# A change to a kernel

A Trainium2 kernel in raw Bass. Each change is traced through the code before it is run; then its result is given, and at the end why.

## The inputs

From the reference program:

~~~python
D_MODEL = 1024
BATCH = 1
SEQ = 256
DEPTH = 1
MEM_LEN = 256
ROPE_THETA = 500000.0
EPS = 1e-6
NEG = -1e30
Q_BLOCK = 128
N_BRANCH = 3
BRANCH_WIDTH = 512
A_HEADS = 8
A_HEAD_DIM = 64
A_ROT = A_HEAD_DIM // 4
IDX_HEADS = 8
IDX_DIM = 64
IDX_ROT = IDX_DIM // 4
TOPK_MAX = 256
B_HEADS = 8
B_NOPE = 64
B_ROPE = 32
B_VDIM = 64
B_QK = B_NOPE + B_ROPE
B_Q_RANK = 384
B_KV_RANK = 256
M_HEADS = 4
M_HEAD_DIM = 128
SPLITS = (
    A_HEADS * A_HEAD_DIM,
    A_HEADS * A_HEAD_DIM,
    A_HEADS * A_HEAD_DIM,
    IDX_HEADS * IDX_DIM,
    IDX_DIM,
    IDX_HEADS,
    BRANCH_WIDTH,
    B_Q_RANK,
    B_KV_RANK,
    B_ROPE,
    BRANCH_WIDTH,
    M_HEADS * M_HEAD_DIM,
    BRANCH_WIDTH,
    N_BRANCH * D_MODEL,
)
D_IN = (4 * A_HEADS * A_HEAD_DIM + IDX_DIM + IDX_HEADS + BRANCH_WIDTH
        + B_Q_RANK + B_KV_RANK + B_ROPE + BRANCH_WIDTH
        + M_HEADS * M_HEAD_DIM + BRANCH_WIDTH + N_BRANCH * D_MODEL)
CHUNK = 64
DA_HEADS = 4
DA_QK_DIM = D_MODEL // 16
def setup_inputs(seed=0):
    out = dict(first_inputs(seed))
    for name, value in second_inputs(seed + 1).items():
        if name != "x":
            out[name + "_2"] = value
    return out
def setup_inputs(seed=0):
    import zlib
    import numpy as np
    out = dict(_drawn_inputs(seed))
    spreads = {}
    factors = {'g_qn_a': 4.446,
     'g_kn_a': 7.616,
     'g_cq': 5.809,
     'g_ckv': 5.054,
     'g_qn_b': 5.232,
     'g_kn_b': 5.168,
     'g_mem': 8.0,
     'g_qn_m': 6.777,
     'g_kn_m': 7.871,
     'da_out_norm_2': 2.77,
     'norm_cross_2': 8.0,
     'norm_mem_2': 4.029,
     'cross_q_norm_2': 8.0,
     'cross_k_norm_2': 5.317,
     'b_group_2': 28.64,
     'b_expert_2': 29.377,
     'gla_out_norm_2': 4.15,
     'norm_ffn_2': 8.0}
    for name, (base, spread) in spreads.items():
        noise = np.random.default_rng([zlib.crc32(name.encode()), seed]).standard_normal(out[name].shape)
        drawn = base * np.exp(spread * noise) if base else spread * noise
        out[name] = __import__('jax').numpy.asarray(drawn.astype(out[name].dtype))
    for name, factor in factors.items():
        out[name] = (out[name] * factor).astype(out[name].dtype)
    return out
~~~

## The kernel

This version passes the check below. Parts that the changes do not touch are left out, as marked.

~~~python
import math
from contextlib import ExitStack
import numpy as np
import concourse.bass as bass
from concourse import mybir
F32 = mybir.dt.float32
I32 = mybir.dt.int32
U32 = mybir.dt.uint32
ALU = mybir.AluOpType
ACT = mybir.ActivationFunctionType
AX_X = mybir.AxisListType.X
P = 128
D = 1024
S = 256
TT = S // P
KD = D // P
# ... lines 17 to 34 left out
GC_NORM, GC_MEM, GC_MIX, GC_CROSS, GC_MEM2, GC_FFN, GC_CQ, GC_CKV, GC_GATEB, GC_N = 0, 8, 16, 24, 32, 40, 48, 51, 53, 55
GB_A, GB_B, GB_M, GB_DA, GB_DAO, GB_GLAO, GB_X, GB_ROUTE, GB_LAM, GB_N = 0, 128, 320, 576, 704, 832, 960, 1472, 1508, 1764
def two_block_layer(nc, A, out):
    ctx = ExitStack()
    with ctx:
# ... lines 40 to 45 left out
        X = sb("X", TT * D)
        XT = sb("XT", KD * S)
        R1 = sb("R1", TT * D)
        R2 = sb("R2", KD * S)
# ... lines 50 to 52 left out
        ZT = sb("ZT", 3072)
        SQ = sb("SQ", 2048)
# ... lines 55 to 62 left out
        before = sb("before", P)
# ... lines 64 to 69 left out
        GB = sb("GB", GB_N)
# ... lines 71 to 77 left out
        SM, EX = SME[:, 0:1024], SME[:, 1024:2048]
# ... lines 79 to 83 left out
        RS = sb("RS", 32)
        SMALL = sb("SMALL", 80)
# ... lines 86 to 91 left out
        X3, R1v, R3v = v2(X), v2(R1), v2(R3)
        ZTv = v2(ZT)
        XT3, R2T = kt(XT[:, :], KD), kt(R2[:, :], KD)
# ... lines 95 to 164 left out
        rows_squared = sem("rows_squared")
        rows_normed = sem("rows_normed")
        heads_normed = sem("heads_normed")
# ... lines 168 to 277 left out
        def slot_of(name):
            c = chunk_at[name]
            width = chunks[c][1]
            k = SLOT // width
            return slots[c % RING][:, 0:k * width].rearrange("p (k n) -> p k n", k=k)
        acc_no, aux_no, aux_uses, last_job = {}, {}, [0] * 4, {}
        def wait_full(eng, key):
            if key in acc_no:
                n = acc_no[key]
                eng.wait_ge(acc_full[n % 2], n // 2 + 1)
                return ACC[n % 2]
            b, n = aux_no[key]
            eng.wait_ge(aux_full[b], n + 1)
            return AUX[b]
        def wait_drained(eng, key):
            if key in acc_no:
                n = acc_no[key]
                eng.wait_ge(acc_free[n % 2], n // 2 + 1)
            else:
                b, n = aux_no[key]
                eng.wait_ge(aux_free[b], n + 1)
        def free_sem(key):
            return acc_free[acc_no[key] % 2] if key in acc_no else aux_free[aux_no[key][0]]
# ... lines 301 to 308 left out
        first_unit, n_units = {}, 0
# ... lines 310 to 358 left out
        def _(pe):
            def acc(key):
                n = len(acc_no)
                acc_no[key] = n
                if n >= 2:
                    pe.wait_ge(acc_free[n % 2], n // 2)
                return ACC[n % 2], acc_full[n % 2]
            def aux(b, key):
                n = aux_uses[b]
                aux_uses[b] += 1
                aux_no[key] = (b, n)
                if n:
                    pe.wait_ge(aux_free[b], n)
                return AUX[b], aux_full[b]
            def wait_chunk(name):
                c = chunk_at[name]
                pe.wait_ge(slot_landed[c % RING], landed_value[c])
            def project(name, lhs, k=KD, a=0, width=512, key=None, between=None):
                wait_chunk(name)
                bank, full = acc(key or name)
                w = slot_of(name)
                for t in range(TT):
                    if t and between:
                        between()
                    for i in range(k):
                        mm = nc.tensor.matmul(bank[:, t * 512:t * 512 + width], lhs[:, i, t * P:(t + 1) * P],
                                              w[:, i, a:a + width], start=(i == 0), stop=(i == k - 1))
                mm.then_inc(full, 1)
                last_job[name] = key or name
            def project_t(name, rhs, tiles=4, m=P, between=None):
                wait_chunk(name)
                bank, full = acc(name)
                w = slot_of(name)
                for j in range(tiles):
                    if j == 2 and between:
                        between()
                    for i in range(KD):
                        mm = nc.tensor.matmul(bank[0:m, j * S:(j + 1) * S], w[:, i, j * P:j * P + m],
# ... lines 397 to 414 stand in the diff
                score, value, dims = branches[name]
                U = len(units[name])
                for s in range(a, U + 3 if b is None else b):
                    if s < U:
                        u = first_unit[name] + s
                        t, h = units[name][s]
                        nk = keys_of(t)
                        bank, full = aux(SB0 + u % 2, ("S", u))
                        for i in range(2):
                            mm = score(bank[:, i * nk:(i + 1) * nk], t, h, i, nk)
                        mm.then_inc(full, 1)
                    if 2 <= s < U + 2:
                        u = first_unit[name] + s - 2
                        t, h = units[name][s - 2]
                        nk = keys_of(t)
                        pe.wait_ge(normed, u + 1)
                        bank, full = aux(TB, ("T", u))
                        e = blocks(u, nk)
                        heads = 1 if name == "DA" else 2
                        for j in range(nk // P):
                            for i in range(heads):
                                mm = nc.tensor.transpose(bank[:, (j * heads + i) * P:(j * heads + i + 1) * P],
                                                         e[:, i, j * P:(j + 1) * P], ident[:, :])
                        mm.then_inc(full, 1)
                    if s >= 3:
                        u = first_unit[name] + s - 3
                        t, h = units[name][s - 3]
                        nk = keys_of(t)
                        wait_drained(pe, ("T", u))
                        bank, full = aux(OB, ("O", u))
                        p = buf(PT, u)
                        for d in range(dims):
                            for j in range(nk // P):
                                first, last = j == 0, j == nk // P - 1
                                if name == "DA":
                                    mm = nc.tensor.matmul(bank[:, 0:P], p[:, j * P:(j + 1) * P], value(j, h, d),
                                                          start=first, stop=last)
                                else:
                                    mm = nc.tensor.matmul(bank[:, d * 256:(d + 1) * 256], value(j, h, d),
                                                          p[:, j * 256:(j + 1) * 256], start=first, stop=last)
                        mm.then_inc(full, 1)
# ... lines 456 to 475 left out
            bank, full = aux(3, "gains")
            nc.tensor.transpose(bank[:, 0:GC_N], GR[:, :], ident[0:GC_N, 0:GC_N]).then_inc(full, 1)
# ... lines 478 to 505 left out
            for n in range(8):
                t, h = n // 4, n % 4
                nk = keys_of(t)
                bank, full = aux(n % 4, ("dots", n))
# ... lines 510 to 512 left out
                mm.then_inc(full, 1)
# ... lines 514 to 543 left out
            def end_b():
                attend("B", 8)
                pe.wait_ge(heads_normed, 5)
# ... lines 547 to 557 left out
            wait_drained(pe, ("O", first_unit["A"] + 7))
# ... lines 559 to 562 left out
            for n in (1, 2):
                project(f"gate{n}0", XT3)
                project(f"gate{n}1", XT3)
                wait_drained(pe, ("O", first_unit["ABM"[n]] + len(units["ABM"[n]]) - 1))
# ... lines 567 to 583 left out
            bank, full = acc("gate_z")
# ... lines 585 to 587 left out
            mm.then_inc(full, 1)
# ... lines 589 to 592 left out
            pe.wait_ge(heads_normed, 6)
# ... lines 594 to 598 left out
            for t in range(TT):
                bank, full = acc(("intra", t))
# ... lines 601 to 606 left out
                mm.then_inc(full, 1)
            bank, full = aux(3, "kend")
# ... lines 609 to 612 left out
            mm.then_inc(full, 1)
# ... lines 614 to 616 left out
            for c in range(3):
                bank, full = aux(c, ("state", c))
# ... lines 619 to 621 left out
                mm.then_inc(full, 1)
            project("dv", XT3)
            wait_drained(pe, ("intra", 1))
            wait_drained(pe, ("state", 2))
            for t in range(TT):
                bank, full = aux(3, ("gla", t))
                for h in range(4):
                    o = bank[:, h * P:(h + 1) * P]
                    nc.tensor.matmul(o, ATT[:, t, h, :], GV[:, t, h * P:(h + 1) * P], start=True, stop=False,
                                     skip_group_check=True)
                    for c in range(2):
                        if 2 * t + c:
                            mm = nc.tensor.matmul(bank[64 * c:64 * c + 64, h * P:(h + 1) * P],
                                                  QLZ[:, h, t * P + 64 * c:t * P + 64 * c + 64],
                                                  ST[:, 2 * t + c - 1, h // 2, :], start=False, stop=(c == 1),
                                                  skip_group_check=True)
                mm.then_inc(full, 1)
# ... lines 639 to 642 left out
            attend("DA", 0, 2)
            project("ckv2", R2T)
            attend("DA", 2, 8)
            def end_da():
                attend("DA", 8)
                pe.wait_ge(mix_ready, 1)
                for t in range(TT):
                    turn(2 * t + 1, ("mix", t, 1))
            project("ckv3", R2T, between=end_da)
            pe.wait_ge(heads_normed, 8)
# ... lines 653 to 694 stand in the diff
            mm.then_inc(full, 1)
            pe.wait_ge(route_ready, 1)
            bank, full = aux(1, "ranks")
            nc.tensor.matmul(bank[:, 0:32], before[:, :], R_sel[:, 0, :], start=True, stop=True)
            nc.tensor.matmul(bank[:, 32:64], before[:, :], R_sel[:, 1, :], start=True, stop=False)
# ... lines 700 to 707 stand in the diff
                                          start=True, stop=False, skip_group_check=True)
            mm.then_inc(moe_picks_turned, 1)
            def gather():
                for h in range(2):
                    for t in range(TT):
                        mm = nc.tensor.matmul(AUX[h][:, :], M_pick[:, t, :], ZTv[:, t, h * 512:(h + 1) * 512],
                                              start=(t == 0), stop=(t == TT - 1))
                mm.then_inc(moe_gathered, 1)
            def turn_input():
                for j in range(KD):
# ... lines 718 to 721 left out
            wait_drained(pe, "router")
# ... lines 723 to 726 left out
            with pe.Fori(0, PAIRS) as i:
# ... lines 728 to 730 left out
                for k in range(KD):
                    for e in range(2):
                        mm = nc.tensor.matmul(AUX[2][64 * e:64 * e + 64, :], M_xt[:, k, 64 * e:64 * e + 64],
                                              m_slot[e][:, k, :], start=(k == 0), stop=(k == KD - 1))
# ... lines 735 to 737 left out
                for k in range(KD):
                    for e in range(2):
                        mm = nc.tensor.matmul(AUX[3][64 * e:64 * e + 64, :], M_xt[:, k, 64 * e:64 * e + 64],
                                              m_slot[2 + e][:, k, :], start=(k == 0), stop=(k == KD - 1))
# ... lines 742 to 764 left out
                for t in range(TT):
                    for h in range(2):
                        mm = nc.tensor.matmul(ACC[t][:, h * 512:(h + 1) * 512], M_place[:, t * P:(t + 1) * P],
                                              M_o[:, h * 512:(h + 1) * 512], start=False, stop=False,
                                              skip_group_check=True)
# ... lines 770 to 772 left out
            with pe.If(fullest > CAP):
                pe.wait_ge(moe_input, PAIRS + 1)
                with pe.Fori(0, N_EXPERTS) as e:
                    for s in range(3):
                        pe.wait_ge(all_landed[s], e * 16 + 16)
                    for t in range(TT):
# ... lines 779 to 790 left out
                        for k in range(4):
                            for h in range(2):
                                mm = nc.tensor.matmul(ACC[t][:, h * 512:(h + 1) * 512], M_hidt[:, k, :],
                                                      g_down[:, k, h * 512:(h + 1) * 512], start=False, stop=False,
                                                      skip_group_check=True)
# ... lines 796 to 802 left out
        def _(sp):
            sp.dma_start(R1v, rows(A["mem"])).then_inc(mem_landed, 16)
            for dst, src in gains:
                sp.dma_start(dst, src).then_inc(gains_landed, 16)
            sp.dma_start(X3, rows(A["x"])).then_inc(x_landed, 16)
            for c, (name, width, parts) in enumerate(chunks):
                if c >= RING:
                    wait_full(sp, last_job[chunks[c - RING][0]])
                for first, src in parts:
                    k, n = src.shape[1], src.shape[2]
                    dst = slot_of(name)[:, 0:k, first:first + n]
                    sp.dma_start(dst, src).then_inc(slot_landed[c % RING], 16)
                if c == RING - 1:
                    for dst, src in small:
                        sp.dma_start(dst, src, allow_slow_non_contiguous=dst.dtype == I32).then_inc(small_landed, 16)
# ... lines 818 to 828 left out
            for name, a, b in (("w_group_2", 0, 4), ("w_expert_2", 4, 36)):
                sp.dma_start(kt(WR, KD)[:, :, a:b], A[name][0].rearrange("(k p) n -> p k n", p=P)).then_inc(router_landed, 16)
            for s in (4, 5):
                sp.dma_start(dsts[s], WD[s - 4].rearrange("(k p) n -> p k n", p=P)).then_inc(moe_landed[s], 16)
            for s in order:
                c = max(c for c in range(len(chunks)) if c % RING == s)
                wait_full(sp, last_job[chunks[c][0]])
                w = (WG, WG, WU, WU)[s]
                sp.dma_start(dsts[s], w[s % 2].rearrange("(k p) n -> p k n", p=P)).then_inc(moe_landed[s], 16)
            with sp.Fori(0, PAIRS - 1) as i:
                for group, used in enumerate((moe_gate, moe_up, moe_down)):
                    src = [expert_parts(2 * group + j, i * 2 + (2 + j)) for j in range(2)]
                    sp.wait_ge(used, i + 1)
                    for j in range(2):
                        sp.dma_start(dsts[2 * group + j], src[j]).then_inc(moe_landed[2 * group + j], 16)
            sp.wait_ge(flag_ready, 1)
            fullest = sp.value_load(FLAG[0:1, 0:1])
            with sp.If(fullest > CAP):
                sp.wait_ge(moe_down, PAIRS)
                for w, dst, landed in ((WG, m_slot[0], 0), (WU, m_slot[1], 1), (WD, g_down, 2)):
                    sp.dma_start(dst, w[0].rearrange("(k p) n -> p k n", p=P)).then_inc(all_landed[landed], 16)
# ... lines 850 to 861 left out
        def _(pool):
            steps = [0]
            def link(ins):
                steps[0] += 1
                ins.then_inc(pool_steps, 1)
                pool.wait_ge(pool_steps, steps[0])
# ... lines 868 to 892 left out
            g.tensor_scalar(pref[:, 8:12], iota[:, 0:4], -1.0, 4.0, ALU.mult, ALU.add).then_inc(consts_ready, 1)
# ... lines 894 to 922 left out
            pool.wait_ge(heads_normed, 3)
# ... lines 924 to 926 left out
            g.memset(SMALL[:, 72:73], 0.0).then_inc(roped, 1)
            pool.wait_ge(heads_normed, 4)
            for t in range(TT):
                rope(heads(PJ3, t, PJ_QA, 16, 64), t, 0, 8, 2, 16)
            g.memset(SMALL[:, 73:74], 0.0).then_inc(roped, 1)
            for k in range(2):
                wait_full(pool, ("O", first_unit["M"] + 2 + k))
# ... lines 934 to 942 left out
            g.tensor_tensor(QP, kt(GQ, 2), kt(EP, 2), ALU.mult)
            g.tensor_tensor(QN, kt(GQ, 2), kt(EN, 2), ALU.mult)
            g.tensor_tensor(KE, kt(GK, 2), kt(EE, 2), ALU.mult).then_inc(gla_products, 1)
        @block.scalar
        def _(act):
            a_ = nc.scalar
            steps = [0]
            def link(ins):
# ... lines 951 to 960 stand in the diff
            sq_calls = [0]
            def square_heads(src, dst, w):
                if sq_calls[0]:
                    act.wait_ge(squares_used, sq_calls[0])
                sq_calls[0] += 1
                a_.activation(dst, src, ACT.Square, scale=w ** -0.5).then_inc(squares_ready, 1)
            def drain(key, pairs):
                bank = wait_full(act, key)
                for dst, src in pairs:
                    last = a_.activation(dst, src(bank), ACT.Copy)
                last.then_inc(free_sem(key), 1)
            def by_token(T3, c, width=512):
                return [(T3[:, t, c:c + width], lambda b, t=t: b[:, t * 512:t * 512 + width]) for t in range(TT)]
            def drain_turned(key, dst, n, rows_=P):
                t = key[1]
                drain(key, [(dst[0:rows_, :, t * P:(t + 1) * P],
                             lambda b: b[0:rows_, 0:n * P].rearrange("p (k q) -> p k q", k=n))])
            def drain_padded(key, dst):
                t = key[1]
                view = dst.rearrange("p (h i) q -> p h i q", i=2)
                drain(key, [(view[64 * i:64 * i + 64, :, i, t * P:(t + 1) * P],
                             lambda b, i=i: b[64 * i:64 * i + 64, :].rearrange("p (k q) -> p k q", k=4)) for i in range(2)])
            def soften(name, a=0, b=None):
                U = len(units[name])
                for s in range(a, U + 2 if b is None else b):
                    if s < U:
                        u = first_unit[name] + s
# ... lines 988 to 994 left out
                    if s >= 2:
                        u = first_unit[name] + s - 2
                        nk = keys_of(units[name][s - 2][0])
                        n = nk if name == "DA" else 2 * nk
                        bank = wait_full(act, ("T", u))
                        if u >= 2:
                            wait_full(act, ("O", u - 2))
                        a_.activation(buf(PT, u)[:, 0:n], bank[:, 0:n], ACT.Copy).then_inc(free_sem(("T", u)), 1)
            act.wait_ge(consts_ready, 1)
            square_rows(0, R1v, R3v, [(mem_landed, 16)])
            act.wait_ge(rows_normed, 1)
# ... lines 1006 to 1008 left out
            drain("mk", by_token(R1v, 0))
            wait_drained(act, "mk")
            square_heads(R1v[:, :, 0:512], SQ[:, 0:1024].rearrange("p (t n) -> p t n", t=TT), 128)
            drain("mv", by_token(R1v, 512))
            drain("cq", by_token(PJ3, PJ_CQ, 384))
            drain("small", by_token(PJ3, PJ_KI, 360))
            wait_drained(act, "cq")
            wait_drained(act, "small")
            act.wait_ge(rows_normed, 4)
            for t in range(TT):
                for j, (c, w) in enumerate(((PJ_CQ, 384), (PJ_CKV, 256))):
                    junk = ((SM[:, 0:384], SM[:, 384:640]), (SM[:, 640:1024], EX[:, 768:1024]))[t][j]
                    last = a_.activation(junk, PJ3[:, t, c:c + w], ACT.Square, scale=w ** -0.5,
                                         accum_out=SMALL[:, 68 + 2 * t + j:69 + 2 * t + j])
            last.then_inc(rows_squared, 1)
            drain("qi", by_token(PJ3, PJ_QI))
            drain("uq0", by_token(QB, 0))
            drain("uq1", by_token(QB, 512, 256))
            wait_drained(act, "uq1")
            square_heads(QB, SQ[:, 0:1536].rearrange("p (t n) -> p t n", t=TT), 96)
            for g in range(2):
                drain(f"ukv{g}", [(T[:, t, 4 * g:4 * g + 4, :],
# ... lines 1031 to 1033 left out
            for t in range(TT):
                drain_padded(("qi", t), QPAD)
                drain(("ki", t), [(KIT[:, t * P:(t + 1) * P], lambda b: b[:, 0:P])])
            act.wait_ge(kb_joined, 1)
            square_heads(R2[:, 0:1536], SQ[:, 0:1536], 96)
            drain("qa", by_token(PJ3, PJ_QA))
            for n in range(8):
# ... lines 1041 to 1044 left out
                a_.activation(buf(SM, n)[:, 0:2 * nk], bank[:, 0:2 * nk], ACT.Relu).then_inc(free_sem(("dots", n)), 1)
            drain("ka", by_token(PJ3, PJ_KA))
# ... lines 1047 to 1049 left out
            drain("va", by_token(PJ3, PJ_VA))
            def tanh_of(key, dst, cols_=lambda b: b[:, :], done=None):
                bank = wait_full(act, key)
                a_.activation(dst, cols_(bank), ACT.Tanh, scale=0.5).then_inc(done or tanh_ready, 1)
# ... lines 1054 to 1060 left out
            drain("qm", by_token(PJ3, PJ_QM))
# ... lines 1062 to 1074 left out
            tanh_of("gate00", TH[0], by_half, free_sem("gate00"))
            soften("M", 0, 2)
            wait_drained(act, ("O", first_unit["M"] - 1))
            tanh_of("gate01", TH[1], by_half, free_sem("gate01"))
            soften("M", 2)
            for n in (1, 2):
                for h in range(2):
                    wait_drained(act, f"wb{n - 1}{h}")
                    tanh_of(f"gate{n}{h}", TH[h], by_half, free_sem(f"gate{n}{h}"))
            wait_drained(act, "wb21")
            act.wait_ge(rows_squared, 3)
            square_rows(2, R1v, R3v, [(mem2_landed, 16)])
            act.wait_ge(rows_normed, 6)
            square_rows(3, X3, ZTv, ["wout0", "wout1"])
            drain("ckv0", by_token(R1v, 0))
            drain("gr", [(GRT[:, :], lambda b: b[0:16, 0:S])])
            bank = wait_full(act, "gqk")
            a_.activation(GQ, bank[:, 0:512], ACT.Copy, scale=64 ** -0.5)
            a_.activation(GK, bank[:, 512:1024], ACT.Copy).then_inc(free_sem("gqk"), 1)
# ... lines 1094 to 1097 left out
            last.then_inc(free_sem("gate_z"), 1)
# ... lines 1099 to 1102 left out
            drain("dq", by_token(DQ, 0))
            drain("dk", by_token(DK, 0))
# ... lines 1105 to 1111 left out
            square_heads(PJ[:, 0:2048], SQ[:, :], 64)
            drain("gv", by_token(GV, 0))
            drain("ckv1", by_token(R1v, 512))
# ... lines 1115 to 1119 left out
            a_.activation(SMALL[:, 50:52], SMALL[:, 48:50], ACT.Exp).then_inc(lambda_exp, 1)
            tanh_of("gg", GG, by_half)
            drain("dv", by_token(DV, 0))
            act.wait_ge(heads_normed, 6)
            for t in range(TT):
                drain(("gla", t), [(OG[:, t, :], lambda b: b[:, :])])
            wait_drained(act, ("gla", 1))
            square_heads(OG, SQ[:, 0:1024].rearrange("p (t n) -> p t n", t=TT), 128)
# ... lines 1128 to 1130 left out
            drain("ckv2", by_token(R3v, 0))
            soften("DA", 2)
            for k in range(2):
                wait_drained(act, ("O", first_unit["C"] - 1 - k))
            square_heads(MIXA, SQ[:, 0:1024].rearrange("p (t n) -> p t n", t=TT), 128)
            for h in (1, 0):
                for t in range(TT):
                    drain_turned(("mix", t, h), XT3[:, 4 * h:4 * h + 4, :], 4)
            drain("ckv3", by_token(R3v, 512))
            square_heads(R1[:, :], SQ[:, :], 256)
# ... lines 1141 to 1158 stand in the diff
            for h in range(2):
                last = a_.activation(M_rows[:, h * 512:(h + 1) * 512], AUX[h][:, :], ACT.Copy)
            last.then_inc(moe_rows, 1)
            with act.Fori(0, PAIRS) as i:
                act.wait_ge(moe_gate, i + 1)
                a_.activation(M_th, AUX[2][:, :], ACT.Tanh, scale=0.5).then_inc(moe_tanh, 1)
                act.wait_ge(moe_gathered, i + 2)
                for h in range(2):
                    last = a_.activation(M_rows[:, h * 512:(h + 1) * 512], AUX[h][:, :], ACT.Copy)
# ... lines 1168 to 1183 left out
        def _(dve):
            v = nc.vector
            steps = [0]
            def link(ins):
                steps[0] += 1
                ins.then_inc(dve_steps, 1)
                dve.wait_ge(dve_steps, steps[0])
            def rsqrt(n, src):
                x, y, a, b = (NW[:, i * 32:i * 32 + n] for i in range(4))
                link(v.tensor_scalar(x, src, EPS, None, ALU.add))
                link(v.tensor_scalar(NWI[:, 0:n], x.bitcast(I32), 1, None, ALU.logical_shift_right))
                link(v.tensor_scalar(y.bitcast(I32), NWI[:, 0:n], -1.0, RSQRT_SEED, ALU.mult, ALU.add))
                for k in range(3):
                    link(v.tensor_tensor(a, y, y, ALU.mult))
                    link(v.scalar_tensor_tensor(out=b, in0=a, scalar=-0.5, in1=x, op0=ALU.mult, op1=ALU.mult))
                    dst = RS[:, 0:n] if k == 2 else y
                    link(v.scalar_tensor_tensor(out=dst, in0=b, scalar=1.5, in1=y, op0=ALU.add, op1=ALU.mult))
            def norm_rows(n, src, dst, squared):
                dve.wait_ge(rows_squared, squared)
# ... lines 1203 to 1210 stand in the diff
                        v.tensor_tensor(dst[:, 4 * h:4 * h + 4, t * P:(t + 1) * P],
                                        bank[:, :].rearrange("p (k q) -> p k q", k=4),
                                        GC[:, gain + 4 * h:gain + 4 * h + 4].unsqueeze(2).broadcast_to([P, 4, P]),
                                        ALU.mult).then_inc(free_sem(key), 1)
            sq_calls = [0]
            def norm_heads(squares, groups, w, apply, n_gains):
                sq_calls[0] += 1
                dve.wait_ge(squares_ready, sq_calls[0])
                v.tensor_reduce(MS[:, 0:groups], squares.rearrange("p (g w) -> p g w", g=groups), AX_X,
                                ALU.add).then_inc(squares_used, 1)
                dve.wait_ge(squares_used, sq_calls[0])
                rsqrt(groups, MS[:, 0:groups])
                apply()
            def scale_heads(view, c0, h):
                w = view.shape[2]
                return v.tensor_tensor(view, view, RS[:, c0:c0 + h].unsqueeze(2).broadcast_to([P, h, w]), ALU.mult)
            def gain_heads(view, c, factor=None):
                h, w = view.shape[1], view.shape[2]
                gb = GB[:, c:c + w].unsqueeze(1).broadcast_to([P, h, w])
                if factor is None:
                    return v.tensor_tensor(view, view, gb, ALU.mult)
                return v.scalar_tensor_tensor(out=view, in0=view, scalar=factor, in1=gb, op0=ALU.mult, op1=ALU.mult)
            def hv(ap, h):
                return ap.rearrange("p (h w) -> p h w", h=h)
            def mask_scores(name, u, t, h):
                nk = keys_of(t)
                bank = wait_full(dve, ("S", u))
                if u >= 4:
                    wait_full(dve, ("T", u - 4))
# ... lines 1240 to 1245 left out
                else:
                    ins = v.scalar_tensor_tensor(out=m, in0=b, scalar=scales[name],
                                                 in1=mask.unsqueeze(1).broadcast_to([P, 2, nk]), op0=ALU.mult, op1=ALU.add)
                ins.then_inc(free_sem(("S", u)), 1)
                wait_drained(dve, ("S", u))
                v.tensor_reduce(stat(u, 0), m, AX_X, ALU.max, negate=True).then_inc(masked, 1)
            def normalize(name, u, t, h):
# ... lines 1253 to 1256 left out
                if name == "DA":
                    link(v.tensor_scalar(e[:, 0, :], e[:, 0, :], stat(u, 2)[:, 0:1], None, ALU.mult))
                    link(v.tensor_scalar(stat(u, 2)[:, 1:2], stat(u, 2)[:, 1:2], SMALL[:, 54:55], None, ALU.mult))
                    v.scalar_tensor_tensor(out=e[:, 0, :], in0=e[:, 1, :], scalar=stat(u, 2)[:, 1:2], in1=e[:, 0, :],
                                           op0=ALU.mult, op1=ALU.add).then_inc(normed, 1)
                else:
                    v.tensor_tensor(e, e, stat(u, 2).unsqueeze(2).broadcast_to([P, 2, nk]), ALU.mult).then_inc(normed, 1)
            def take_output(name, u, t, h):
                bank = wait_full(dve, ("O", u))
                free = free_sem(("O", u))
# ... lines 1267 to 1285 left out
            def silu_t(key, dst):
# ... lines 1287 to 1289 left out
                v.scalar_tensor_tensor(out=dst, in0=dst, scalar=1.0, in1=bank[:, :], op0=ALU.add,
                                       op1=ALU.mult).then_inc(free_sem(key), 1)
            dve.wait_ge(consts_ready, 1)
            bank = wait_full(dve, "gains")
            v.tensor_copy(GC[:, :], bank[:, 0:GC_N]).then_inc(free_sem("gains"), 1)
# ... lines 1295 to 1297 left out
            drain_rows("mem", R2T, GC_MEM)
            drain_rows("x0", XT3, GC_NORM)
# ... lines 1300 to 1316 left out
            def apply_km():
# ... lines 1318 to 1322 left out
                ins.then_inc(heads_normed, 1)
            norm_heads(SQ[:, 0:1024], 8, 128, apply_km, 1)
            dve.wait_ge(rows_squared, 3)
# ... lines 1326 to 1331 left out
            for t in range(TT):
                for name, n, dst, gain in (("cq", 3, CQT, GC_CQ), ("ckv", 2, CKVT, GC_CKV)):
                    bank = wait_full(dve, (name, t))
                    v.tensor_tensor(dst[:, :, t * P:(t + 1) * P], bank[:, 0:n * P].rearrange("p (k q) -> p k q", k=n),
                                    GC[:, gain:gain + n].unsqueeze(2).broadcast_to([P, n, P]),
                                    ALU.mult).then_inc(free_sem((name, t)), 1)
            link(v.tensor_scalar(WI, PJ3[:, :, PJ_WI:PJ_WI + 8], 64 ** -0.5 * 8 ** -0.5, None, ALU.mult))
            def apply_heads(per_tile, gain, count=True):
# ... lines 1340 to 1346 left out
                ins.then_inc(heads_normed, 1)
# ... lines 1348 to 1386 left out
            def apply_a(q, k, g0):
                def go():
# ... lines 1389 to 1401 left out
                    ins.then_inc(heads_normed, 1)
# ... lines 1403 to 1414 left out
            for n in range(3):
                for h in range(2):
                    dst = R1v[:, :, h * 512:(h + 1) * 512]
# ... lines 1418 to 1423 left out
                    ins.then_inc(free_sem(key), 1)
# ... lines 1425 to 1432 left out
            for t in range(TT):
                for h in range(2):
                    key = ("merged", t, h)
                    bank = wait_full(dve, key)
                    v.tensor_copy(XT3[:, 4 * h:4 * h + 4, t * P:(t + 1) * P],
                                  bank[:, :].rearrange("p (k q) -> p k q", k=4)).then_inc(free_sem(key), 1)
            def add_to_x(key, h, factor):
                bank = wait_full(dve, key)
                x = X3[:, :, h * 512:(h + 1) * 512]
                v.scalar_tensor_tensor(out=x, in0=bank[:, :].rearrange("p (t n) -> p t n", t=TT), scalar=factor, in1=x,
                                       op0=ALU.mult, op1=ALU.add).then_inc(free_sem(key), 1)
                wait_drained(dve, key)
            norm_rows(2, R1v, R3v, 4)
            add_to_x("wout0", 0, 0.25)
            drain_rows("mem2", R2T, GC_MEM2)
            add_to_x("wout1", 1, 0.25)
            norm_rows(3, X3, ZTv, 5)
            drain_rows("x1", XT3, GC_MIX)
            lam = GB[:, GB_LAM:GB_LAM + 256].rearrange("p (a b d) -> p a b d", a=2, b=2)
            link(v.tensor_tensor(lam[:, :, 0, :], lam[:, :, 0, :], lam[:, :, 1, :], ALU.mult))
            v.tensor_reduce(SMALL[:, 48:50], lam[:, :, 0, :], AX_X, ALU.add).then_inc(lambda_dots, 1)
# ... lines 1454 to 1474 left out
            for t in range(TT):
# ... lines 1476 to 1478 left out
                v.copy_predicated(ATT[:, t, :, :], future[:, :].bitcast(U32).unsqueeze(1).broadcast_to([P, 4, P]),
                                  pb[:, 1]).then_inc(free_sem(("intra", t)), 1)
# ... lines 1481 to 1483 left out
            v.tensor_copy(KEN[64:128, 1, :, :], kb_[64:128]).then_inc(free_sem("kend"), 1)
            dve.wait_ge(tanh_ready, 4)
            bank = wait_full(dve, "gg")
            v.scalar_tensor_tensor(out=GG, in0=GG, scalar=1.0, in1=bank[:, :].rearrange("p (t n) -> p t n", t=TT),
                                   op0=ALU.add, op1=ALU.mult).then_inc(free_sem("gg"), 1)
            for c in range(3):
                bank = wait_full(dve, ("state", c))
                for h in range(2):
                    for i in range(2):
# ... lines 1493 to 1496 left out
                        else:
                            ins = v.scalar_tensor_tensor(out=ST[r, c, h, :], in0=ST[r, c - 1, h, :],
                                                         scalar=DEC[r, 4 * h + c:4 * h + c + 1], in1=u_, op0=ALU.mult, op1=ALU.add)
                ins.then_inc(free_sem(("state", c)), 1)
                wait_drained(dve, ("state", c))
            dve.wait_ge(lambda_exp, 1)
            link(v.tensor_tensor(SMALL[:, 53:54], SMALL[:, 51:52], SMALL[:, 50:51], ALU.subtract))
            link(v.tensor_scalar(SMALL[:, 54:55], SMALL[:, 53:54], -LAM_INIT, None, ALU.add))
            def apply_out(view, gain, factor):
                def go():
                    for t in range(TT):
                        ins = scale_heads(hv(view[:, t, :], 4), 4 * t, 4)
                    link(ins)
                    for t in range(TT):
                        ins = gain_heads(hv(view[:, t, :], 4), gain, factor)
                    ins.then_inc(heads_normed, 1)
                return go
            attention("DA", 0, 2)
            norm_heads(SQ[:, 0:1024], 8, 128, apply_out(OG, GB_GLAO, 0.5), 1)
            dve.wait_ge(heads_normed, 7)
            v.tensor_tensor(GG, GG, OG, ALU.mult).then_inc(mix_ready, 1)
            attention("DA", 2)
# ... lines 1519 to 1538 stand in the diff
                            GB[:, GB_ROUTE:GB_ROUTE + 36].unsqueeze(1).broadcast_to([P, TT, 36]),
                            ALU.add).then_inc(free_sem("router"), 1)
            wait_drained(dve, "router")
            lg, le = R_log[:, :, 0:4], R_log[:, :, 4:36].rearrange("p t (g j) -> p t g j", g=4)
            def first_best(x, n, m, w, one, pr):
                link(v.tensor_reduce(m, x, AX_X, ALU.max))
                link(v.tensor_tensor(w, x, b4(m, n), ALU.is_equal))
                link(v.tensor_tensor(w, w, pr.unsqueeze(1).broadcast_to([P, TT, n]), ALU.mult))
                link(v.tensor_reduce(R_m, w, AX_X, ALU.max))
# ... lines 1548 to 1551 left out
            link(v.tensor_reduce(R_el, R_big.rearrange("p t g j -> p t j g"), AX_X, ALU.add))
            first_best(R_el, 8, R_m1, R_w8, R_s1, pref[:, 0:8])
            link(v.scalar_tensor_tensor(out=R_el, in0=R_s1, scalar=NEG, in1=R_el, op0=ALU.mult, op1=ALU.add))
# ... lines 1555 to 1557 left out
            link(v.tensor_reduce(R_m1, R_exp4, AX_X, ALU.add))
            link(v.scalar_tensor_tensor(out=R_m2, in0=R_exp2, scalar=1.0, in1=R_m1, op0=ALU.add, op1=ALU.mult))
# ... lines 1560 to 1563 left out
            link(v.tensor_tensor(R_w8, R_w8, R_el, ALU.add))
            link(v.tensor_tensor(R_s1, R_s1, R_s2, ALU.add))
            for t in range(TT):
                for dst, src in ((R_gate[:, t, 0:32], R_w8), (R_sel[:, t, :], R_s1)):
                    ins = v.tensor_tensor(hv(dst, 4), R_gs[:, t, :].unsqueeze(2).broadcast_to([P, 4, 8]),
                                          src[:, t, :].unsqueeze(1).broadcast_to([P, 4, 8]), ALU.mult)
# ... lines 1570 to 1580 left out
            v.tensor_tensor(R_over, R_over, R_gate[:, :, 0:32], ALU.mult).then_inc(free_sem("ranks"), 1)
# ... lines 1582 to 1655 left out
~~~

## The check

Each version is built for the chip and then run in the instruction-level simulator with its race detector on. The run must end, and the outputs must be finite and agree with the reference within bounds. A version can fail by a data race, a semaphore race, a deadlock, NaN or inf, wrong values, a read of memory that it has not written, or a refusal by the build. The simulator fills memory that was never written with NaN and refuses most reads of bytes that still belong to an earlier tile.

## Change 1, to the kernel above

~~~diff
--- before.py
+++ after.py
@@ -397,18 +397,31 @@
                                               rhs[:, i, :], start=(i == 0), stop=(i == KD - 1))
                 mm.then_inc(full, 1)
                 last_job[name] = name
+            def project_rows(names, lhs, key, before=lambda t, h: None):
+                for t in range(TT):
+                    bank, full = acc((key, t))
+                    for h in range(2):
+                        before(t, h)
+                        wait_chunk(names[h])
+                        w = slot_of(names[h])
+                        for i in range(KD):
+                            mm = nc.tensor.matmul(bank[:, h * 512:(h + 1) * 512], lhs[:, i, t * P:(t + 1) * P],
+                                                  w[:, i, :], start=(i == 0), stop=(i == KD - 1))
+                    mm.then_inc(full, 1)
+                for name in names:
+                    last_job[name] = (key, TT - 1)
             def turn(b, key):
                 bank, full = aux(b, key)
                 for j, src in enumerate(jobs[key]):
                     mm = nc.tensor.transpose(bank[0:src.shape[1], j * P:(j + 1) * P], src, ident[:, :])
                 mm.then_inc(full, 1)
-            def turn_rows(name, n):
-                for t in range(TT):
+            def turn_rows(name, n, tiles=range(TT)):
+                for t in tiles:
                     pe.wait_ge(rows_normed, 2 * n + t + 1)
                     for g in range(2):
                         turn(2 * t + g, (name, t, g))
-            def wait_turned(name):
-                for t in range(TT):
+            def wait_turned(name, tiles=range(TT)):
+                for t in tiles:
                     for g in range(2):
                         wait_drained(pe, (name, t, g))
             def attend(name, a=0, b=None):
@@ -653,42 +666,57 @@
             for t in range(TT):
                 turn(2 * t, ("mix", t, 0))
             wait_turned("mix")
-            for h in range(2):
-                project(f"wo{h}", XT3)
-            pe.wait_ge(heads_normed, 9)
-            for t in range(TT):
-                for g in range(2):
-                    turn(2 * t + g, ("xk", t, g))
-            turn_rows("x2", 4)
-            wait_turned("x2")
-            for h in range(2):
-                project(f"wcq{h}", XT3)
-            pe.wait_ge(heads_normed, 10)
-            for t in range(TT):
+            def during_wo(t, h):
+                if (t, h) == (1, 0):
+                    pe.wait_ge(heads_normed, 9)
+                    for t in range(TT):
+                        for g in range(2):
+                            turn(2 * t + g, ("xk", t, g))
+                elif (t, h) == (1, 1):
+                    turn_rows("x2", 4, [0])
+            project_rows(("wo0", "wo1"), XT3, "wo", during_wo)
+            wait_turned("x2", [0])
+            def during_wcq(t, h):
+                if (t, h) == (0, 1):
+                    turn_rows("x2", 4, [1])
+                elif (t, h) == (1, 0):
+                    wait_turned("x2", [1])
+                elif (t, h) == (1, 1):
+                    turn_queries(0)
+            def turn_queries(t):
+                pe.wait_ge(heads_normed, 10 + t)
                 for g in range(2):
                     turn(2 * t + g, ("xq", t, g))
+            project_rows(("wcq0", "wcq1"), XT3, "wcq", during_wcq)
+            turn_queries(1)
             wait_turned("xq")
             wait_turned("xk")
             attend("C", 0, 4)
-            bank, full = acc("wco0")
-            wait_chunk("wco0")
-            w = slot_of("wco0")
-            for h in range(4):
-                attend("C", 4 + h, 5 + h) if h < 3 else None
-                wait_drained(pe, ("O", first_unit["C"] + h))
-                for i in (2 * h, 2 * h + 1):
-                    for t in range(TT):
-                        mm = nc.tensor.matmul(bank[:, t * 512:(t + 1) * 512], XT3[:, i, t * P:(t + 1) * P], w[:, i, :],
-                                              start=(i == 0), stop=(i == KD - 1), skip_group_check=True)
-            mm.then_inc(full, 1)
-            last_job["wco0"] = "wco0"
-            project("wco1", XT3)
-            turn_rows("x3", 5)
-            wait_turned("x3")
+            for t in range(TT):
+                bank, full = acc(("wco", t))
+                for head in range(4):
+                    if t == 0:
+                        if head < 3:
+                            attend("C", 4 + head, 5 + head)
+                        wait_drained(pe, ("O", first_unit["C"] + head))
+                    elif head == 2:
+                        turn_rows("x3", 5, [0])
+                    for h in range(2):
+                        wait_chunk(f"wco{h}")
+                        for i in (2 * head, 2 * head + 1):
+                            mm = nc.tensor.matmul(bank[:, h * 512:(h + 1) * 512], XT3[:, i, t * P:(t + 1) * P],
+                                                  slot_of(f"wco{h}")[:, i, :], start=(i == 0), stop=(i == KD - 1),
+                                                  skip_group_check=True)
+                mm.then_inc(full, 1)
+            for h in range(2):
+                last_job[f"wco{h}"] = ("wco", 1)
             pe.wait_ge(router_landed, 32)
-            bank, full = aux(0, "router")
+            bank, full = aux(2, "router")
             WR3 = WR[:, :].rearrange("p (k n) -> p k n", k=KD)
             for t in range(TT):
+                if t:
+                    turn_rows("x3", 5, [1])
+                wait_turned("x3", [t])
                 for i in range(KD):
                     mm = nc.tensor.matmul(bank[:, 36 * t:36 * t + 36], XT3[:, i, t * P:(t + 1) * P], WR3[:, i, :],
                                           start=(i == 0), stop=(i == KD - 1))
@@ -700,8 +728,8 @@
             nc.tensor.matmul(bank[:, 32:64], ones[:, :], R_sel[:, 0, :], start=False, stop=True)
             nc.tensor.matmul(bank[:, 64:96], ones[:, :], R_sel[:, 0, :], start=True, stop=False)
             nc.tensor.matmul(bank[:, 64:96], ones[:, :], R_sel[:, 1, :], start=False, stop=True).then_inc(full, 1)
-            wait_drained(pe, "wco0")
-            wait_drained(pe, "wco1")
+            for t in range(TT):
+                wait_drained(pe, ("wco", t))
             for t in range(TT):
                 for h in range(2):
                     mm = nc.tensor.matmul(ACC[t][:, h * 512:(h + 1) * 512], ident[:, :], X3[:, t, h * 512:(h + 1) * 512],
@@ -951,10 +979,10 @@
                 steps[0] += 1
                 ins.then_inc(act_steps, 1)
                 act.wait_ge(act_steps, steps[0])
-            def square_rows(n, src, junk, ready):
+            def square_rows(n, src, junk, ready, tiles=range(TT)):
                 for r in ready:
-                    wait_drained(act, r) if isinstance(r, str) else act.wait_ge(*r)
-                for t in range(TT):
+                    wait_drained(act, r) if r in acc_no else act.wait_ge(*r)
+                for t in tiles:
                     last = a_.activation(junk[:, t, :], src[:, t, :], ACT.Square, scale=D ** -0.5,
                                          accum_out=SMALL[:, 64 + t:65 + t])
                 last.then_inc(rows_squared, 1)
@@ -1141,18 +1169,18 @@
             for t in range(TT):
                 for h in range(2):
                     drain_turned(("xk", t, h), CK8[:, 4 * h:4 * h + 4, :], 4)
-            square_rows(4, X3, ZTv, ["wo0", "wo1"])
+            for t in range(TT):
+                square_rows(4, X3, ZTv, [("wo", t)], [t])
             CQN = v2(R2)
-            drain("wcq0", by_token(CQN, 0))
-            drain("wcq1", by_token(CQN, 512))
-            wait_drained(act, "wcq0")
-            wait_drained(act, "wcq1")
-            square_heads(R2[:, :], SQ[:, :], 256)
-            for t in range(TT):
+            for t in range(TT):
+                drain(("wcq", t), [(CQN[:, t, :], lambda b: b[:, :])])
+                wait_drained(act, ("wcq", t))
+                square_heads(CQN[:, t, :], SQ[:, t * D:(t + 1) * D], 256)
                 for h in range(2):
                     drain_turned(("xq", t, h), CQ8[:, 4 * h:4 * h + 4, :], 4)
             soften("C")
-            square_rows(5, X3, ZTv, ["wco0", "wco1"])
+            for t in range(TT):
+                square_rows(5, X3, ZTv, [("wco", t)], [t])
             act.wait_ge(route_exp, 1)
             a_.activation(R_exp, R_dif, ACT.Exp).then_inc(route_exp, 1)
             act.wait_ge(moe_gathered, 1)
@@ -1203,8 +1231,12 @@
                 rsqrt(2, SMALL[:, 64:66])
                 for t in range(TT):
                     v.tensor_scalar(dst[:, t, :], src[:, t, :], RS[:, t:t + 1], None, ALU.mult).then_inc(rows_normed, 1)
-            def drain_rows(name, dst, gain):
-                for t in range(TT):
+            def norm_tile(t, src, dst, squared):
+                dve.wait_ge(rows_squared, squared)
+                rsqrt(1, SMALL[:, 64 + t:65 + t])
+                v.tensor_scalar(dst[:, t, :], src[:, t, :], RS[:, 0:1], None, ALU.mult).then_inc(rows_normed, 1)
+            def drain_rows(name, dst, gain, tiles=range(TT)):
+                for t in tiles:
                     for h in range(2):
                         key = (name, t, h)
                         bank = wait_full(dve, key)
@@ -1519,20 +1551,28 @@
             norm_heads(SQ[:, 0:1024], 8, 128, apply_out(MIXA, GB_DAO, 1.0 - LAM_INIT), 1)
             def apply_cross(T, gain):
                 def go():
-                    link(scale_heads(hv(T[:, :], 8), 0, 8))
-                    gain_heads(hv(T[:, :], 8), gain).then_inc(heads_normed, 1)
+                    for h in range(T.shape[1] // 256):
+                        head = T[:, 256 * h:256 * h + 256]
+                        ins = v.scalar_tensor_tensor(out=head, in0=head, scalar=RS[:, h:h + 1], in1=GB[:, gain:gain + 256],
+                                                     op0=ALU.mult, op1=ALU.mult)
+                    ins.then_inc(heads_normed, 1)
                 return go
-            norm_heads(SQ[:, :], 8, 256, apply_cross(R1, GB_X + 256), 1)
-            add_to_x("wo0", 0, 1.0)
-            add_to_x("wo1", 1, 1.0)
-            norm_rows(4, X3, ZTv, 6)
-            drain_rows("x2", XT3, GC_CROSS)
-            norm_heads(SQ[:, :], 8, 256, apply_cross(R2, GB_X), 1)
+            norm_heads(SQ[:, :], 8, 256, apply_cross(R1[:, :], GB_X + 256), 1)
+            def add_tile(key, t):
+                bank = wait_full(dve, (key, t))
+                v.tensor_tensor(X3[:, t, :], bank[:, :], X3[:, t, :], ALU.add).then_inc(free_sem((key, t)), 1)
+                wait_drained(dve, (key, t))
+            for t in range(TT):
+                add_tile("wo", t)
+                norm_tile(t, X3, ZTv, 6 + t)
+                drain_rows("x2", XT3, GC_CROSS, [t])
+            for t in range(TT):
+                norm_heads(SQ[:, t * D:(t + 1) * D], 4, 256, apply_cross(R2[:, t * D:(t + 1) * D], GB_X), 1)
             attention("C")
-            add_to_x("wco0", 0, 1.0)
-            add_to_x("wco1", 1, 1.0)
-            norm_rows(5, X3, ZTv, 7)
-            drain_rows("x3", XT3, GC_FFN)
+            for t in range(TT):
+                add_tile("wco", t)
+                norm_tile(t, X3, ZTv, 8 + t)
+                drain_rows("x3", XT3, GC_FFN, [t])
             b4 = lambda ap, n: ap.unsqueeze(2).broadcast_to([P, TT, n])
             bank = wait_full(dve, "router")
             v.tensor_tensor(R_log, bank[:, 0:72].rearrange("p (t n) -> p t n", t=TT),
~~~

### Trace

1. The diff, hunk by hunk.
 - PE helpers: adds `project_rows` (one ACC bank per token tile, two 512-column halves), and gives `turn_rows` and `wait_turned` a `tiles` argument.
 - PE main: wo, wcq and wco become per-tile jobs keyed `("wo",t)`, `("wcq",t)`, `("wco",t)`. The xk, x2, xq and x3 turns move in between. The router moves from aux bank 0 to aux bank 2, and the x3 tile 1 turn moves inside its loop.
 - PE before the ACC preload: waits on `("wco",t)`.
 - ACT: `square_rows` gets `tiles` and tests `r in acc_no`. x2 and x3 are squared per tile; wcq is drained and squared per tile (R2, SQ, SMALL 64/65).
 - DVE helpers: `norm_tile`, and `drain_rows` with `tiles`.
 - DVE main: `apply_cross` fused per head, `add_tile`, per-tile norms (X3, ZTv, XT3, RS).

2. Counts of `rows_squared` and `rows_normed`. The previous DVE wait was `norm_rows(3, X3, ZTv, 5)`. ACT now increments once per tile: x2 gives 6 and 7, x3 gives 8 and 9. DVE waits `6 + t` and `8 + t`. `norm_tile` increments `rows_normed` once per tile, so x2 yields 9, 10 and x3 yields 11, 12; `turn_rows` waits `2 * n + t + 1`, which is 9, 10 for n=4 and 11, 12 for n=5. These agree.

3. ACC numbering. wo0, wo1 were two `acc` calls; `("wo",0)`, `("wo",1)` are also two, and likewise wcq and wco. Parity is unchanged, so the later `ACC[t]` preload is still guarded by `wait_drained(pe, ("wco", t))`. Inside one bank pair, the halves `h * 512` floats are 2048 bytes apart, so wco's interleaved groups each have a PSUM bank of their own, and a `start` at i=0 clears only its own 2 KiB, as the Trainium skill states for the zero region.

4. wo, tile by tile. t=0 runs both halves and increments full. At t=1, h=0, PE waits `heads_normed` 9, which DVE raises in `norm_heads(... apply_cross(R1[:, :], ...))` before `add_tile("wo", 0)`. The xk turns go to banks 0 to 3, and ACT drains them before `square_rows(4 ...)`. At t=1, h=1, PE waits `rows_normed` 9: DVE adds wo 0 (full already), ACT squares tile 0, DVE normalizes. No cycle appears. Does `drain_rows("x2", XT3, GC_CROSS, [0])` overwrite what wo still reads? It writes tokens 0:128; the remaining matmuls read `XT3[:, i, 128:256]`, and DVE has already waited for `("wo",0)` full. Disjoint.

5. wcq. At (0,1) PE turns x2 tile 1 into banks 2, 3, last used by xk tile 1 and drained by ACT; `rows_normed` 10 needs only wo 1, which is full. At (1,0) it waits for the x2 tile 1 drains. At (1,1) `turn_queries(0)` waits `heads_normed` 10: ACT drains `("wcq",0)`, waits on its own drain, squares 1024 columns into `SQ[:, 0:1024]`; DVE reduces 4 groups of 256 and scales. Banks 0, 1 were freed by the x2 tile 0 drains, checked by `wait_turned("x2", [0])`. `turn_queries(1)` then waits 11, the second `norm_heads`. The ACT and DVE `sq_calls` each gain one, so `squares_ready` and `squares_used` still pair.

6. `apply_cross`. Each head is [P,256], RS column is [P,1], gain slice is [P,256], all SBUF from partition 0; RS is linked in `rsqrt`. `add_tile` has one PSUM input and one SBUF input of 1024 columns each. Both are legal shapes. The `r in acc_no` test hashes a tuple holding a semaphore when `ready` has `(mem_landed, 16)`; nothing printed defines that object's hash, so it is not counted as a fault.

7. Weight slots. `last_job` becomes `("wo",1)` and so on, keys present in `acc_no`, so SP's `wait_full` resolves, and a slot is refilled only after the tile 1 job has read it.

8. wco. U is 4 for C, since the loop runs `attend("C", 4 + head, 5 + head)` up to s=6 and s ends at U+2. At head 3 the O of unit 3 has been issued at s=6. At t=1, head 2, PE turns x3 tile 0 into aux 0, 1 after `rows_normed` 11. That needs wco 0 full, already incremented, the end of DVE's `attention("C")` and ACT's `soften("C")`, whose PE work has been issued. DVE then drains x3 tile 0 into tokens 0:128, and PE still reads only tokens 128:256. PE goes on to complete `("wco",1)`.

9. Router. PE executes `bank, full = aux(2, "router")`. Let bank 2 have had k earlier uses. `aux` waits `aux_free[2] >= k`, which the drains of those earlier uses supply, sets `aux_no["router"] = (2, k)` and leaves `aux_uses[2]` at k+1. The t=0 pass runs `wait_turned("x3", [0])` and eight matmuls into columns 0:36. No increment is attached yet: `mm.then_inc(full, 1)` stands after the whole t loop.

10. The t=1 pass begins `if t: turn_rows("x3", 5, [1])`. After `rows_normed` 12 it calls `turn(2 * t + g, ...)`, with g=0: `turn(2, ("x3", 1, 0))`. Is that the router's own bank? Yes, 2*1+0 = 2. `aux(2, ...)` finds n = k+1 and emits `pe.wait_ge(aux_free[2], k + 1)`.

11. Who supplies that last increment? The k earlier users give one each, total k. The (k+1)th is the router's: the DVE add into `R_log` ends in `.then_inc(free_sem("router"), 1)`, behind `bank = wait_full(dve, "router")`. That waits `aux_full[2] >= k+1`, raised only by the router's last matmul of t=1, which PE issues after the blocked wait. DVE does not even reach it: it sits in `drain_rows("x3", XT3, GC_FFN, [1])`, waiting for the full of `("x3",1,0)`, whose transpose is behind the same PE wait. No other printed line increments `aux_free[2]` for this use. The cycle is PE on router drain, router drain on PE.

12. The old code escaped this: `turn_rows("x3", 5)` and `wait_turned("x3")` both preceded the `aux(0, "router")` call. Bank 0 or 1 would meet no such claim at t=1; bank 2 does.

13. Ranking. Steps 2 to 8 leave no race or bad count that is met earlier. Step 11 is certain on every schedule, since the wait is in PE program order and its only source lies behind it. The forecast is that PE stops at the x3 tile 1 turn with the router half accumulated, DVE waits for that turn, and the run never ends.

Verdict before the run: it deadlocks (chance of passing: 3 in 100).

### Result

The version deadlocked.

~~~text
DeadlockException: Deadlock detected!
simulate(): machine quiescent with 36 timeline(s) still parked — deadlock:
  core 0 I-1783: parked on SemWait { wait: SyncWait { sync_type: semaphore, id: 121, ant_name: Some("aux_free2"), wait_mode: sem_ge_imm, wait_value: Some(52), wait_reg: None }, receive_overhead_ns: 29 }
  core 0 I-2831: parked on SemWait { wait: SyncWait { sync_type: semaphore, id: 148, ant_name: Some("route_exp"), wait_mode: sem_ge_imm, wait_value: Some(1), wait_reg: None }, receive_overhead_ns: 8 }
[cut]
~~~

## Trying a fix

Steps 10 and 11 found this. The cut message's first line, aux_free2 at value 52, fits their k + 1 with k = 51. The second, route_exp at 1, fits ACT waiting downstream. A repair must keep the open router bank off both tile 1 turns; bank 0 does.

~~~diff
--- before.py
+++ after.py
@@ -712,5 +712,5 @@
                 last_job[f"wco{h}"] = ("wco", 1)
             pe.wait_ge(router_landed, 32)
-            bank, full = aux(2, "router")
+            bank, full = aux(0, "router")
             WR3 = WR[:, :].rearrange("p (k n) -> p k n", k=KD)
             for t in range(TT):
~~~

The tile 1 turns claim banks 2 and 3, so neither waits for the router. Bank 0 was last used by the x3 tile 0 turn, which DVE drains before it needs tile 1. The ranks keep bank 1, and the later `wait_drained(pe, "router")` still stands. Bank 0 is also where the router was before the change, which suits left-out users. The remaining risk is a race or wrong value that the deadlock hid after this point. Chance of passing: 88 in 100.

The patched version passed the check.

The pass confirms that the router's bank was the fault. The patched version was not run on a chip. The patch cures it: both tile 1 turns claim other banks, and their place between the router's two passes stays. It takes back one line of the change and adds no order, since the router must wait for tile 0's drains anyway. By the printed code, sending tile 1's turns to banks 0 and 1 and leaving the router in bank 2 should also avoid the wait.

## Why change 1 failed

The rule is in the code: `aux` counts a use when the bank is claimed and makes the next claim wait until every earlier use is drained. A job still open on a bank therefore admits no second claim from the same engine. Before the change both x3 turns and their waits stood ahead of the router's claim. A chip would hang too: PE takes its waits in program order, and nothing else printed raises that semaphore for the router.

The trace in hindsight. The forecast was right. Steps 10 and 11 decided it, and step 12 correctly names what protected the earlier kernel and which banks would meet no such claim; the pass with the router in bank 0 bears that out.

Step 6 left the hash of the semaphore tuple in `r in acc_no` open. The build reached simulation, and the patched version, which keeps that test, passed, so the doubt is settled. Steps 4, 5 and 8, on disjoint XT3 tokens and the absence of earlier cycles, are borne out in the simulator by the same pass. Step 8 leaned on parts of `attention` and `soften` that are left out. No second fault showed.

To carry over. When work that takes buffers is moved inside an accumulation job still open on a bank, compute which bank each inner call claims at every loop trip: a claim on the open bank waits for a drain that cannot come until the job ends.
